# A change to a kernel

A Trainium2 kernel in raw Bass. Each change is traced through the code before it is run; then its result is given, and at the end why.

## The inputs

From the reference program:

~~~python
D_MODEL = 1024
BATCH = 1
SEQ = 512
DEPTH = 2
CTX_LEN = 256
GRID_W = 64
N_MOD = 9
D_FF = 2816
POOL_WINDOWS = (2, 4, 8, 16)
POOL_GROUP = 64
POOL_WIDTH = POOL_GROUP * len(POOL_WINDOWS)
MLA_HEADS = 4
MLA_NOPE = 64
MLA_ROPE = 32
MLA_V = 64
MLA_Q_RANK = 384
MLA_KV_RANK = 256
MLA_WIDTH = MLA_HEADS * MLA_V
DIFF_HEADS = 4
DIFF_DIM = 64
DIFF_V = 2 * DIFF_DIM
DIFF_WIDTH = DIFF_HEADS * DIFF_V
MIX_WIDTH = POOL_WIDTH + MLA_WIDTH + DIFF_WIDTH
IN_POOL = POOL_WIDTH
IN_MLA = MLA_Q_RANK + MLA_KV_RANK + MLA_ROPE
IN_DIFF = 3 * DIFF_HEADS * 2 * DIFF_DIM
IN_WIDTH = IN_POOL + IN_MLA + IN_DIFF
ROPE_BASE = 10000.0
Q_BLOCK = 128
EPS = 1e-6
kernel_name = "hymba_pool_mla_diff_macaron"
F32 = jnp.float32
_drawn_inputs = setup_inputs
def setup_inputs(seed: int = 0) -> dict:
    key = jax.random.key(seed)
    ks = iter(jax.random.split(key, 32))
    def nrm(shape, scale):
        return jax.random.normal(next(ks), shape, F32) * scale
    def gain(shape):
        return 1.0 + nrm(shape, 0.02)
    L = DEPTH
    return {
        "x": nrm((BATCH, SEQ, D_MODEL), 1.0),
        "c": nrm((BATCH, D_MODEL), 1.0),
        "ctx": nrm((BATCH, CTX_LEN, D_MODEL), 1.0),
        "c_ctx": nrm((D_MODEL,), 1.0),
        "w_mod": nrm((L, D_MODEL, N_MOD * D_MODEL), 0.5 * D_MODEL ** -0.5),
        "b_mod": nrm((L, N_MOD * D_MODEL), 0.01),
        "ffn1_norm": gain((L, D_MODEL)),
        "ffn1_w1": nrm((L, D_MODEL, D_FF), D_MODEL ** -0.5),
        "ffn1_w3": nrm((L, D_MODEL, D_FF), D_MODEL ** -0.5),
        "ffn1_w2": nrm((L, D_FF, D_MODEL), D_FF ** -0.5),
        "mix_norm": gain((L, D_MODEL)),
        "w_in": nrm((L, D_MODEL, IN_WIDTH), D_MODEL ** -0.5),
        "w_out": nrm((L, MIX_WIDTH, D_MODEL), MIX_WIDTH ** -0.5),
        "pool_w": nrm((L, len(POOL_WINDOWS), POOL_GROUP, POOL_GROUP), POOL_GROUP ** -0.5),
        "pool_scale": 1.0 + nrm((L, POOL_WIDTH), 0.1),
        "mla_q_norm": gain((L, MLA_Q_RANK)),
        "mla_w_uq": nrm((L, MLA_Q_RANK, MLA_HEADS * (MLA_NOPE + MLA_ROPE)), MLA_Q_RANK ** -0.5),
        "mla_kv_norm": gain((L, MLA_KV_RANK)),
        "mla_w_ukv": nrm((L, MLA_KV_RANK, MLA_HEADS * (MLA_NOPE + MLA_V)), MLA_KV_RANK ** -0.5),
        "diff_lambda": nrm((L, 4, DIFF_DIM), 0.1),
        "diff_subln": gain((L, DIFF_V)),
        "ffn2_norm": gain((L, D_MODEL)),
        "ffn2_w1": nrm((L, D_MODEL, D_FF), D_MODEL ** -0.5),
        "ffn2_w3": nrm((L, D_MODEL, D_FF), D_MODEL ** -0.5),
        "ffn2_w2": nrm((L, D_FF, D_MODEL), D_FF ** -0.5),
        "final_norm": gain((D_MODEL,)),
    }
def setup_inputs(seed=0):
    import zlib
    import numpy as np
    out = dict(_drawn_inputs(seed))
    spreads = {}
    factors = {'b_mod': 3.601,
     'ffn1_norm': 8.0,
     'mix_norm': 8.0,
     'pool_scale': 2.881,
     'mla_q_norm': 8.0,
     'mla_w_uq': 3.284,
     'mla_kv_norm': 8.0,
     'diff_lambda': 8.0,
     'diff_subln': 42.873,
     'ffn2_norm': 8.0,
     'final_norm': 7.956}
    for name, (base, spread) in spreads.items():
        noise = np.random.default_rng([zlib.crc32(name.encode()), seed]).standard_normal(out[name].shape)
        drawn = base * np.exp(spread * noise) if base else spread * noise
        out[name] = __import__('jax').numpy.asarray(drawn.astype(out[name].dtype))
    for name, factor in factors.items():
        out[name] = (out[name] * factor).astype(out[name].dtype)
    return out
~~~

## The kernel

This version passes the check below. Parts that the changes do not touch are left out, as marked.

~~~python
import math
from contextlib import ExitStack
import numpy as np
import concourse.bass as bass
from concourse import mybir
P = 128
D, SEQ, CTX, DEPTH = 1024, 512, 256, 2
TOK = SEQ + CTX
BLK = 512
TAIL = 320
SHIFT_AT = TOK
GRID_W = 64
# ... lines 13 to 20 left out
HEADS = 4
NOPE, ROPE, MV = 64, 32, 64
QR, KVR = 384, 256
DDIM = 64
# ... lines 25 to 33 left out
MOD_T = 2
# ... lines 35 to 42 left out
T_POOL, T_Q, T_KV, T_KR, T_DQ, T_DK, T_DV, T_IN = 0, 2, 5, 7, 8, 12, 16, 20
# ... lines 44 to 57 left out
    def add(layer, what, n, kt, ctx, arg=0):
        nonlocal base
        sweeps.append(dict(layer=layer, what=what, n=n, kt=kt, ctx=ctx, arg=arg, base=base))
# ... lines 61 to 79 left out
def mod_tile(w):
# ... lines 81 to 83 left out
    if w["layer"] == 1 and w["what"] == "ffn1_down" and w["arg"] == 0:
# ... lines 85 to 91 left out
    return w["what"] == "out" or w["what"].endswith("_down") and w["arg"] == GROUPS - 1
def steps_of(L):
    spans = [(0, SEQ, 0, TOK)] + ([(SEQ, CTX, SEQ, CTX)] if L < DEPTH - 1 else [])
    return [(2 * m + e, q0 + b * P, k0, nk) for m in range(HEADS // 2) for q0, nq, k0, nk in spans
            for b in range(nq // P) for e in range(2)]
def pieces_of(L):
# ... lines 98 to 106 stand in the diff
    return sum(1 for task in TASKS[:count] if task[2] == who)
SWAPPED = [T_DQ + h for h in range(HEADS)] + [T_DK + h for h in range(HEADS)] + [T_KR]
SWAP_SLOT = [0, 1, 2, 3, 4, 5, 6, 0, 3]
N_ACT, N_DVE = read_out("a", len(TASKS)), read_out("d", len(TASKS))
N_STEPS = [len(steps_of(i)) for i in range(DEPTH)]
N_PIECES = [len(pieces_of(i)) for i in range(DEPTH)]
N_SLOT = 4
IN_LATENT = 4
N_IN = sum(w["n"] for w in plan_sweeps() if w["layer"] == 0 and w["what"] == "in")
def units_before(w, what):
    return sum(v["n"] for v in plan_sweeps() if v["base"] < w["base"] and v["what"].endswith(what))
def mods_before(L):
    first = next(w["base"] for w in plan_sweeps() if w["layer"] == L and w["what"] == "in")
    return 2 + sum(1 for v in plan_sweeps() if v["base"] < first and mod_tile(v) is not None)
# ... lines 121 to 126 left out
def build(nc, t, out):
    SWEEPS = plan_sweeps()
    with ExitStack() as stack:
        def sb(name, cols, dt=F32, parts=P):
            return stack.enter_context(nc.sbuf_tensor(name, [parts, cols], dt))
        def sem(name):
            return stack.enter_context(nc.semaphore(name))
        def overlay(*specs):
            with ExitStack() as s:
                return [s.enter_context(nc.sbuf_tensor(n, [P, c], dt)) for n, c, dt in specs]
# ... lines 137 to 140 left out
        ident = sb("ident", P)
# ... lines 142 to 148 left out
        bias = [sb(f"bias{i}", 2) for i in range(2)]
# ... lines 150 to 156 left out
        neg_max = sb("neg_max", 3 * N_SLOT)
        exp_sum = sb("exp_sum", 3 * N_SLOT)
        inv_sum = sb("inv_sum", 3 * N_SLOT)
        sub_sum = sb("sub_sum", max(N_STEPS))
        rstd = sb("rstd", TOK)
        buf = [sb(f"buf{i}", TOK) for i in range(4)]
        act_buf, hid_buf, sq = buf[0], buf[1], buf[2:4]
        x_sum = buf[0]
        pool_c, pool_inv = buf[0][:, 0:SEQ], buf[1][:, 0:2 * N_COUNTS]
        rs_q, rs_kv = buf[2], buf[3]
        q_rot = buf[2]
        p_d, p_m = buf[2], buf[3]
        mod_w, mod_acc, *mod_part = overlay(("mod_w", KD * MOD_W, F32), ("mod_acc", 2 * MOD_W, F32),
                                            ("mod_part0", FG * 8 * MOD_T, F32), ("mod_part1", FG * 8 * MOD_T, F32))
        pool_a, pool_b = overlay(("pool_a", 2 * TOK, F32), ("pool_b", 2 * TOK, F32))
# ... lines 172 to 181 stand in the diff
        proj, v_mla = overlay(("proj", T_IN * TOK, F32), ("v_mla", (TOK // P) * 256, F32))
        x_tok, pro_shift, c_rows, rows, lam_row, silu_wide, scale_row = overlay(
            ("x_tok", (TOK // P) * D, F32), ("pro_shift", KD * D, F32), ("c_rows", P, F32), ("rows", 3 * P, F32),
            ("lam_row", DEPTH * 4 * DDIM, F32), ("silu_wide", KD * 32, F32), ("scale_row", D, F32))
        mod_rows = [x_tok[:, 0:D], scale_row]
        lam_prod = buf[0]
        x_ssq = sub_sum[:, 0:TOK // P]
        h_hi = sb("h_hi", FG * TOK, F32R)
        h_lo = sb("h_lo", FG * TOK, F32R)
        pt_d, squares, *pt_m = (proj[:, (T_DV + i) * TOK:(T_DV + i + 1) * TOK] for i in range(4))
        cos_d, sin_d = (v_tok[:, i * SEQ:(i + 1) * SEQ] for i in range(2))
        swapped = [v_mla[:, i * SEQ:(i + 1) * SEQ] for i in range(3)] + [v_tok[:, i * SEQ:(i + 1) * SEQ] for i in range(2, 6)]
        inv_rows = wk_n[:, 4 * MV:6 * MV]
        pair = [stack.enter_context(nc.psum_tensor(f"pair{i}", [P, 1024], F32)) for i in range(4)]
        raw_full = [sem(f"raw_full{s}") for s in range(2)]
        hi_ready = [sem(f"hi_ready{s}") for s in range(2)]
        lo_ready = [sem(f"lo_ready{s}") for s in range(2)]
        unit_done = [sem(f"unit_done{s}") for s in range(2)]
        pair_free = [sem(f"pair_free{s}") for s in range(2)]
        krope_full = sem("krope_full")
        c_full = sem("c_full")
# ... lines 203 to 218 left out
        tables_full = sem("tables_full")
# ... lines 220 to 240 left out
        silu_done = sem("silu_done")
        hid_ready = sem("hid_ready")
        in_done = [sem("in_done0"), sem("in_done1")]
        hhi_ready = sem("hhi_ready")
        row_freed = sem("row_freed")
# ... lines 246 to 251 stand in the diff
        kr_roped = sem("kr_roped")
        q_roped = sem("q_roped")
        lat_sq = sem("lat_sq")
        lat_sum = sem("lat_sum")
        lat_done = sem("lat_done")
        lat_log = sem("lat_log")
        lat_rstd = sem("lat_rstd")
        krot_out = sem("krot_out")
# ... lines 260 to 262 left out
        task_done = sem("task_done")
        out_act = sem("out_act")
        out_dve = sem("out_dve")
        pool_ready = sem("pool_ready")
        pool_chain = sem("pool_chain")
        s_ready = [sem(f"s_ready{s}") for s in range(3)]
        max_ready = [sem(f"max_ready{s}") for s in range(3)]
        exp_done = [sem(f"exp_done{s}") for s in range(3)]
# ... lines 271 to 279 left out
        o_diff = sem("o_diff")
        o_mla = sem("o_mla")
# ... lines 282 to 316 left out
        def tile(tensor, k, n=TOK, at=0):
            return tensor[:, bass.ds(k * TOK + at, n)]
# ... lines 319 to 325 left out
        def x_evicted(n):
            return sum(1 for m in range(n + 1) if (m in X_BY_ACT) == (n in X_BY_ACT))
# ... lines 328 to 332 left out
                [:, :, 256 + 2 * part:258 + 2 * part]
        def out_of(p, n):
            return [(0, SEQ, p[:, CTX:CTX + SEQ])] + [(SEQ, CTX, p[:, 0:CTX])] * (n == TOK)
        def norm_of(w):
            L = w["layer"]
# ... lines 338 to 346 stand in the diff
            i = 2 * (c % N_SLOT) + s if s < 2 else 2 * N_SLOT + c % N_SLOT
            return slice(i, i + 1)
        def acc_mla(L, c):
            return pair[1][:, TOK:1024] if c < N_STEPS[L] - 1 else pair[2][:, P:3 * P]
        def acc_diff(L, c):
            return pair[0][:, TOK:TOK + P] if c < N_STEPS[L] - 1 else pair[2][:, 0:P]
# ... lines 353 to 355 left out
        def x_gained_at(k, n=SEQ, at=0):
            return x_gained[:, k * SEQ + at:k * SEQ + at + n]
        def task_pair(a):
            return pair[TASKS[a][3]]
        def o_diff_at(h, at, n=P):
            return tile(proj, T_DQ + h, n, at)
        def o_mla_at(h, at, n=P):
# ... lines 363 to 367 left out
        def _(sp):
            sp.dma_start(c_rows[0:KD, :], as_rows(t["c"][0])).then_inc(c_full, 16)
            sp.dma_start(c_rows[KD:2 * KD, :], as_rows(t["c_ctx"])).then_inc(c_full, 16)
            sp.dma_start(ident[:, :], t["k_ident"]).then_inc(c_full, 16)
            def load_x(a):
                src = t["x"][0][a * P:(a + 1) * P, :] if a < SEQ // P else t["ctx"][0][a * P - SEQ:(a + 1) * P - SEQ, :]
                sp.dma_start(x_tok[:, a * D:(a + 1) * D], src).then_inc(x_full[a], 16)
# ... lines 375 to 379 left out
            def load_unit(w, i, s, first):
                if not (first and w["base"] == 0):
                    sp.wait_ge(lo_ready[s], w["base"] + i)
                dst = raw_w[s][:, 0:w["kt"] * P].rearrange("p (k c) -> p k c", c=P)
# ... lines 384 to 388 left out
                else:
                    sp.dma_start(dst, cols(w, i, s)).then_inc(raw_full[s], 16)
            def load_mod(w, i, before, L):
                if w["layer"] == 0 and w["what"] == "ffn2_up" and w["arg"] == 0 and isinstance(i, int):
                    sp.wait_ge(pv_diff, N_STEPS[0])
                if not (isinstance(before, int) and before == 0):
                    sp.wait_ge(mod_sum, 2 * KD * before)
# ... lines 396 to 398 left out
            def swap(L, j, s, n):
                sp.wait_ge(in_done[s], n)
                slot, half = SWAP_SLOT[j], (DDIM if j < 2 * HEADS else ROPE) // 2
                if slot > 2:
                    sp.wait_ge(pool_ready, 2 * (L + 1))
                if slot in SWAP_SLOT[:j]:
                    sp.wait_ge(roped, 2 * HEADS * L + SWAP_SLOT.index(slot) + 1)
                elif L:
                    sp.wait_ge(mla_out, N_PIECES[0])
                lo, hi = (0, P) if j < 2 * HEADS else (NOPE, NOPE + ROPE)
                for p in range(lo, hi, half):
                    sp.dma_start(swapped[slot][p:p + half, :],
                                  tile(proj, SWAPPED[j], SEQ)[p ^ half:(p ^ half) + half, :]).then_inc(swap_full[slot], 16)
# ... lines 412 to 425 left out
            for q, w in enumerate(SWEEPS):
# ... lines 427 to 432 left out
                if q == 0:
                    load_first_mod(0, pro_shift)
                if u0 is not None:
                    load_mod(w, 0, batches, 0 if u0 < UNITS_MOD else 1)
                if w["what"] == "in" and w["arg"] == T_DK:
                    sp.wait_ge(pool_ready, 2 * (w["layer"] + 1))
                    for dst, name in ((cos_d, "k_cos_d"), (sin_d, "k_sin_d")):
                        sp.dma_start(dst, t[name]).then_inc(tables_full, 16)
                cut = (UNITS_MOD - u0) // MOD_T if u0 is not None and u0 < UNITS_MOD < u0 + MOD_T * w["n"] else w["n"]
                if w["what"] == "in" and w["arg"] >= T_DK:
                    for s in range(2):
                        load_unit(w, 1, s, False)
                        swap_of(w, 1, s)
                    if w["arg"] == T_DV:
                        swap(w["layer"], 2 * HEADS, 1, N_IN * w["layer"] + IN_LATENT)
                for a, b in ((1, cut), (cut, w["n"])):
                    if a < b and not (w["what"] == "in" and w["arg"] >= T_DK):
                        with sp.Fori(a, b) as i:
# ... lines 451 to 456 left out
                if w["what"] == "in" and w["arg"] == 0:
                    sp.dma_start(pool_inv, t["k_pool_inv"]).then_inc(counts_full, 16)
                if w["what"] == "in" and w["arg"] == 6:
                    sp.wait_ge(poolw_zero, w["layer"] + 1)
                    for g in range(len(WINDOWS)):
                        e = 64 * (g % 2)
                        sp.dma_start(pool_w[e:e + 64, (g // 2) * P + e:(g // 2) * P + e + 64],
                                     t["pool_w"][w["layer"]][g]).then_inc(poolw_full, 16)
                if w["what"] == "in" and w["arg"] == T_DV:
                    L = w["layer"]
                    load_unit(SWEEPS[q + 1], 0, 0, True)
                    load_unit(SWEEPS[q + 1], 0, 1, True)
                    for s in range(2):
# ... lines 470 to 485 stand in the diff
                for e in range(2):
                    sp.wait_ge(fin_out[e], a + 1)
                sp.dma_start(out[0][a * P:(a + 1) * P, :], x_tok[:, a * D:(a + 1) * D]).then_inc(stored, 16)
            sp.wait_ge(stored, 16 * (SEQ // P))
        @block.tensor
        def _(pe):
            pe.wait_ge(c_full, 16 * 3)
            pe.transpose(pair[2][:, 0:2 * KD], c_rows[0:2 * KD, :], ident[0:2 * KD, 0:2 * KD]).then_inc(c_done, 1)
            def small_columns():
                pe.wait_ge(small_full, 16 * N_SMALL)
                pe.wait_ge(ones_ready, 1)
                for L in range(DEPTH):
                    pe.transpose(pair[3][:, L * P:L * P + UNITS_MOD], rows[0:UNITS_MOD, L * P:(L + 1) * P],
                                 ident[0:UNITS_MOD, 0:UNITS_MOD])
                pe.transpose(pair[3][:, 2 * P:2 * P + G_ROWS], rows[0:G_ROWS, 2 * P:3 * P], ident[0:G_ROWS, 0:G_ROWS])
# ... lines 501 to 555 left out
            def values_mla(L, c):
                h, at, k0, nk = steps_of(L)[c]
                last, st0 = N_STEPS[L] - 1, sum(N_STEPS[:L])
# ... lines 559 to 561 left out
                if c == last:
                    pe.wait_ge(o_diff, st0 + c + 1)
                else:
                    if st0 + c > 1:
                        pe.wait_ge(o_mla, (st0 + c) // 2)
                    pe.wait_ge(exp_done[1], st0 + c + 3)
# ... lines 568 to 577 left out
            def turn_diff(L, h, n):
                pe.wait_ge(scaled, L * HEADS + h + 1)
                if h >= 2:
                    pe.wait_ge(mix_ready, L * HEADS + h - 1)
                elif h == 1:
                    pe.wait_ge(mla_out, sum(N_PIECES[:L + 1]))
                else:
                    pe.wait_ge(pt_mla, sum(N_STEPS[:L + 1]))
# ... lines 586 to 588 left out
            def row(w, k, s, part=None, ends=(0, None)):
# ... lines 590 to 592 left out
                last = w["kt"] - 1 if ends[1] is None else ends[1]
# ... lines 594 to 669 left out
            def out_pair(w):
                L, n, st1 = w["layer"], width(w, 0), sum(N_STEPS[:w["layer"] + 1])
                last = N_STEPS[L] - 1
                open_slot(w, 0, 0, True)
                for s in range(2):
                    pe.wait_ge(exp_done[s], st1)
                pe.wait_ge(o_mla, st1 // 2 - 1)
                pe.wait_ge(o_diff, st1 - 1)
                pe.wait_ge(out_dve, L * N_DVE + 1)
                row(w, 0, 0)
                values_mla(L, last)
                pe.wait_ge(out_dve, L * N_DVE + 2)
# ... lines 682 to 685 left out
                pe.wait_ge(mla_out, sum(N_PIECES[:L]) + N_PIECES[L] // 2)
# ... lines 687 to 689 left out
                pe.wait_ge(mla_out, sum(N_PIECES[:L + 1]))
                row(w, 3, 0)
                for h in range(1, HEADS):
                    turn_diff(L, h, n)
                    pe.wait_ge(mix_ready, L * HEADS + h)
                    row(w, M_DIFF + h - 1, 0)
                    row(w, 2 + h, 1)
                pe.wait_ge(mix_ready, L * HEADS + HEADS)
# ... lines 698 to 759 left out
            def mixer(L):
                w_last = [w for w in SWEEPS if w["layer"] == L and w["what"] == "in"][-1]
# ... lines 762 to 766 left out
                def task_start(a):
                    before = [b for b in range(a) if TASKS[b][3] == TASKS[a][3]]
                    if before:
                        who = TASKS[before[-1]][2]
                        freed, each = (out_act, N_ACT) if who == "a" else (out_dve, N_DVE)
                        pe.wait_ge(freed, L * each + read_out(who, before[-1] + 1))
# ... lines 773 to 788 stand in the diff
                    dst = task_start(a)
                    if what == "pool":
                        for b, m in halves(nq_all):
# ... lines 792 to 799 stand in the diff
                        for e in range(2):
                            for k in range(2):
                                mm = pe.matmul(dst[:, e * 512:e * 512 + 256], tile(proj, T_KV + k, P, (2 * arg + e) * P),
                                               wk_v[:, k * 256:(k + 1) * 256], start=(k == 0), stop=(k == 1))
                    elif what == "kn":
                        for b, m in halves(TOK):
                            for k in range(2):
                                mm = pe.matmul(dst[:, b:b + m], wk_n[:, k * 256 + arg * P:k * 256 + (arg + 1) * P],
                                               tile(proj, T_KV + k, m, b), start=(k == 0), stop=(k == 1))
                    else:
                        for b, m in halves(nq_all):
                            for k in range(3):
                                lhs = (wq_n[:, k * 256 + arg * P:k * 256 + (arg + 1) * P] if arg < 2
                                       else wq_r[:, k * P:(k + 1) * P])
# ... lines 814 to 840 stand in the diff
                        pe.wait_ge(out_act, (L + 1) * N_ACT)
                        pe.wait_ge(q_roped, L + 1)
                        pe.wait_ge(krot_out, L + 1)
                    if st0 + c:
                        pe.wait_ge(exp_done[2], st0 + c)
                    for a, m in halves(nk):
                        mm = pe.matmul(pair[2][:, a:a + m], mla_q(h, P, at), mla_k(h, m, k0 + a), start=True, stop=True)
                    mm.then_inc(s_ready[2], 1)
                def transposes_diff(c):
# ... lines 850 to 852 left out
                    for a in range(steps[c][3] // P):
                        mm = pe.transpose(pair[3][:, a * P:(a + 1) * P], p_d[:, a * P:(a + 1) * P], ident[:, :])
                    mm.then_inc(t_diff, 1)
                def transposes_mla(c):
                    pe.wait_ge(exp_done[2], st0 + c + 1)
# ... lines 858 to 861 left out
                def values_diff(c):
                    h, at, k0, nk = steps[c]
                    pe.wait_ge(pt_diff, st0 + c + 1)
                    if c == n_steps - 1:
                        pe.wait_ge(exp_done[2], st0 + n_steps)
                    else:
                        if st0 + c:
                            pe.wait_ge(o_diff, st0 + c)
                        pe.wait_ge(exp_done[0], st0 + c + 2)
                    for a in range(nk // P):
                        kt = k0 // P + a
                        mm = pe.matmul(acc_diff(L, c), pt_d[:, a * P:(a + 1) * P],
                                       v_tok[:, kt * 512 + h * P:kt * 512 + (h + 1) * P],
# ... lines 875 to 881 stand in the diff
                    if c < n_steps:
                        scores_mla(c)
                    if c:
                        transposes_mla(c - 1)
                        values_diff(c - 1)
# ... lines 887 to 924 left out
        def _(act):
            def small(dst, src):
                act.dma_start(dst, src).then_inc(small_full, 16)
# ... lines 928 to 949 left out
            def split_hi(w, i, s, first):
                act.wait_ge(raw_full[s], (w["base"] + i + 1) * 16)
                if is_krope(w, s):
                    act.wait_ge(krope_full, 16 * (HEADS - 1) * (w["layer"] + 1))
                if not (first and w["base"] == 0):
                    act.wait_ge(unit_done[s], w["base"] + i)
                act.copy(hi_w[s][:, 0:w["kt"] * P], raw_w[s][:, 0:w["kt"] * P]).then_inc(hi_ready[s], 1)
# ... lines 957 to 967 left out
            def latent_rstd(L):
# ... lines 969 to 975 left out
                act.activation(rs_q[:, 0:m], rs_q[:, 0:m], ACT.Exp, scale=-0.5).then_inc(lat_rstd, 1)
# ... lines 977 to 979 left out
            def std(src, w_cols, n):
# ... lines 981 to 984 left out
                act.activation(rstd[:, 0:w_cols], rstd[:, 0:w_cols], ACT.Exp, scale=-0.5).then_inc(std_ready, 1)
            def shift_high(w):
                act.wait_ge(scale_ready, cnt["n"] // KD + 1)
                shift, _ = norm_of(w)
                act.copy(shift_cols(0), mod[:, shift:shift + 2 * KD].rearrange("p (k e) -> p k e", e=2))\
                   .then_inc(shift_hi, 1)
            def square_tok(n):
                a = X_ORDER[n]
                act.wait_ge(xt_done, n + 1)
                act.activation(x_tok[:, a * D:(a + 1) * D], x_tok[:, a * D:(a + 1) * D], ACT.Square,
                               accum_out=x_ssq[:, a:a + 1]).then_inc(ssq_ready, 1)
            def x_out(n):
                act.wait_ge(xt_done, n + 1)
                act.copy(x_by_token(X_ORDER[n]), turned_x(n)).then_inc(xt_out[0], 1)
# ... lines 999 to 1013 left out
            def norm_x(w_cols, w):
                if w is not None:
# ... lines 1016 to 1032 left out
                    elif w["base"] == 0:
# ... lines 1034 to 1042 left out
                        act.copy(mod_rows[0], pair[2][:, :]).then_inc(mrow_out[0], 1)
# ... lines 1044 to 1054 left out
                if w is not None and w["base"] == 0:
                    act.wait_ge(lam_ready, 1)
                    act.activation(lam_exp[:, :], lam_sum[:, :], ACT.Exp).then_inc(lam_ready, 1)
            def finish(w, i, s):
                n, what = w["base"] + i + 1, w["what"]
                parts = list(enumerate(halves(width(w, s))))
                if what.endswith("_up"):
                    if s == 0:
                        act.wait_ge(pair_free[0], n)
                        for e, (a, m) in parts:
                            ins = act.activation(act_buf[:, a:a + m], act_buf[:, a:a + m], ACT.Silu,
                                                 bias=bias[0][:, e:e + 1])
                        ins.then_inc(silu_done, 1)
                    else:
                        act.wait_ge(hid_ready, cnt["h"] + i + 1)
                        act.copy(tile(h_hi, i, width(w, 1)), hid_buf[:, 0:width(w, 1)]).then_inc(hhi_ready, 1)
# ... lines 1071 to 1083 left out
                        to = tile(proj, w["arg"] + 2 * i + s, m, a)
# ... lines 1085 to 1127 left out
                    cnt["n"] += KD
                if w["what"].endswith("_up"):
                    cnt["h"] += FG
            def mixer(L):
                w_last = [w for w in SWEEPS if w["layer"] == L and w["what"] == "in"][-1]
# ... lines 1133 to 1138 stand in the diff
                        act.wait_ge(task_done, L * len(TASKS) + a + 1)
                        g = L * G_LAYER + G_POOL + arg
                        act.activation(tile(n_hi, M_POOL + arg, nq_all), task_pair(a)[:, 0:nq_all], ACT.Identity,
# ... lines 1142 to 1156 stand in the diff
                    elif what == "uq" and arg == 2:
                        ins = act.activation(q_rot[:, 0:nq_all], src[:, 0:nq_all], ACT.Identity, scale=SC_MLA)
                    else:
                        of, m = (mla_k, TOK) if what == "kn" else (mla_q, nq_all)
                        for e in range(2):
# ... lines 1162 to 1178 stand in the diff
                    acc = acc_diff(L, c)
                    act.activation(o_diff_at(h, at), acc, ACT.Identity, scale=inv_sum[:, slot(c, 0)])
                    act.activation(squares[:, c % 6 * P:(c % 6 + 1) * P], acc, ACT.Square,
                                   scale=inv_sum[:, slot(c, 0)], accum_out=sub_sum[:, c:c + 1]).then_inc(o_diff, 1)
                def probabilities_mla(c):
                    nk = steps[c][3]
# ... lines 1185 to 1187 left out
                    act.copy(pt_m[c % 2][:, 0:nk], pair[3][:, 0:nk]).then_inc(pt_mla, 1)
                def turn_inverse(c):
                    act.wait_ge(pv_mla, (st0 + c + 1) // 2)
                    if st0 + c > 1:
                        act.wait_ge(o_mla, (st0 + c) // 2)
                    act.copy(inv_rows, acc_mla(L, c)[:, P:2 * P]).then_inc(inv_turned, 1)
                def high_mla(c):
                    h, at, k0, nk = steps[c]
# ... lines 1196 to 1208 stand in the diff
                    if c:
                        out_diff(c - 1)
                    if c < n_steps:
                        if c:
                            act.wait_ge(t_mla, st0 + c)
                        exponential(c, 2)
# ... lines 1215 to 1218 left out
                act.wait_ge(o_diff, st0 + n_steps)
                act.activation(sub_sum[:, 0:n_steps], sub_sum[:, 0:n_steps], ACT.Ln, bias=eps_col[:, 0:1],
                               scale=1.0 / DIFF_V).then_inc(sub_ready, 1)
                act.wait_ge(sub_ready, 2 * L + 1)
                act.activation(sub_sum[:, 0:n_steps], sub_sum[:, 0:n_steps], ACT.Exp, scale=-0.5).then_inc(sub_ready, 1)
                turn_inverse(n_steps - 1)
                high_mla(n_steps - 1)
                for h in range(HEADS):
                    act.wait_ge(turned_diff, L * HEADS + h + 1)
# ... lines 1228 to 1242 left out
            act.activation(fin_rstd, fin_sum, ACT.Ln, bias=eps_col[:, 0:1], scale=1.0 / D).then_inc(log_ready, 1)
            act.wait_ge(log_ready, cnt["std"] + 1)
            act.activation(fin_rstd, fin_rstd, ACT.Exp, scale=-0.5).then_inc(std_ready, 1)
# ... lines 1246 to 1251 left out
        def _(dve):
# ... lines 1253 to 1312 left out
            def shift_low(w):
                shift, _ = norm_of(w)
# ... lines 1315 to 1379 left out
            def finish(w, i, s):
# ... lines 1381 to 1383 left out
                if what.endswith("_up"):
                    dst = (act_buf, hid_buf)[s]
# ... lines 1386 to 1390 left out
                    dve.tensor_reduce(bias[s][:, :], bias_cols, AX.X, ALU.add).then_inc(pair_free[s], 1)
# ... lines 1392 to 1405 left out
                        dve.tensor_tensor(tile(proj, w["arg"] + 2 * i + s, m, a), src, rstd[:, a:a + m], ALU.mult)
# ... lines 1407 to 1442 left out
            def mod_add(w, i, k0, k1, ahead=0):
# ... lines 1444 to 1462 left out
                at = i * (8 * MOD_T)
# ... lines 1464 to 1466 left out
            def mod_evict(w):
# ... lines 1468 to 1472 left out
                bias = b_mod[:, u:u + MOD_T * n].rearrange("p (b m) -> p b m", m=MOD_T)
# ... lines 1474 to 1479 left out
                link(dve.tensor_scalar(gate[:, :], mod[:, c:c + 16], 1.0 if w["what"] == "out" else 0.5, None, ALU.mult))
# ... lines 1481 to 1555 left out
            def rope(L, j):
                slot, x_t, parts = SWAP_SLOT[j], tile(proj, SWAPPED[j], SEQ), slice(0, P)
                c, sn, done = cos_d, sin_d, roped
                if j == 2 * HEADS:
                    c, sn, done, parts = cos_m[:, :], sin_m[:, :], kr_roped, slice(NOPE, NOPE + ROPE)
                    dve.wait_ge(tabm_full, 16 * 3 * (L + 1))
                else:
                    dve.wait_ge(tables_full, 16 * 2 * (L + 1))
                per, at = ((128, 128 if j == HEADS + 3 else 64) if slot == 0 else (96, 96 if j == 2 * HEADS else 64) if slot == 3
                           else (64, 64))
                dve.wait_ge(swap_full[slot], per * L + at)
                dve.tensor_tensor(swapped[slot][parts, :], swapped[slot][parts, :], sn[parts, :], ALU.mult)
                link(dve.tensor_tensor(x_t[parts, :], x_t[parts, :], c[parts, :], ALU.mult))
                dve.tensor_tensor(x_t[parts, :], x_t[parts, :], swapped[slot][parts, :], ALU.add).then_inc(done, 1)
            def rotate_q(L, a, nq_all):
                dve.wait_ge(tabm_full, 16 * 3 * (L + 1))
                dve.wait_ge(task_done, L * len(TASKS) + a + 1)
# ... lines 1573 to 1580 stand in the diff
            def mixer(L):
                w_last = [w for w in SWEEPS if w["layer"] == L and w["what"] == "in"][-1]
                more = L < DEPTH - 1
                nq_all = TOK if more else SEQ
                for s in range(2):
                    dve.wait_ge(in_done[s], N_IN * (L + 1))
                split_lo(next(w for w in SWEEPS if w["layer"] == L and w["what"] == "out"), 0, 1)
                dve.wait_ge(pool_ready, 2 * (L + 1))
                for a, (what, arg, who, _) in enumerate(TASKS):
                    if what == "pool":
                        dve.wait_ge(pool_hi, 2 * L + arg + 1)
                        g = L * G_LAYER + G_POOL + arg
                        dve.scalar_tensor_tensor(out=tile(n_lo, M_POOL + arg, nq_all), in0=task_pair(a)[:, 0:nq_all],
                                                 scalar=gains[:, g:g + 1],
                                                 in1=tile(n_hi, M_POOL + arg, nq_all).bitcast(F32),
                                                 op0=ALU.mult, op1=ALU.subtract).then_inc(out_dve, 1)
# ... lines 1597 to 1599 left out
                steps, n_steps, st0 = steps_of(L), N_STEPS[L], sum(N_STEPS[:L])
                pieces, pc0 = pieces_of(L), sum(N_PIECES[:L])
                def maxima(c, s):
                    nk = steps[c][3]
                    dve.wait_ge(s_ready[s], st0 + c + 1)
                    dve.tensor_reduce(neg_max[:, slot(c, s)], pair[s][:, 0:nk], AX.X, ALU.max, negate=True)\
                       .then_inc(max_ready[s], 1)
                def combine_diff(c):
                    nk, i = steps[c][3], slot(c, 0).start
                    ratio = inv_sum[:, i + 1:i + 2]
                    for s in range(2):
                        dve.wait_ge(exp_done[s], st0 + c + 1)
# ... lines 1612 to 1617 left out
                def inverse_mla(c):
                    dve.wait_ge(exp_done[2], st0 + c + 1)
                    if st0 + c > 3:
                        dve.wait_ge(pv_mla, (st0 + c) // 2 - 1)
                    dve.reciprocal(inv_sum[:, slot(c, 2)], exp_sum[:, slot(c, 2)]).then_inc(inv_mla, 1)
                def scale_mla(c):
                    h, at, k0, nk = steps[c]
                    dve.wait_ge(inv_turned, (st0 + c + 1) // 2)
                    dve.tensor_tensor(o_mla_at(h, at), acc_mla(L, c)[:, 0:P], inv_rows, ALU.mult).then_inc(o_mla, 1)
                def low_mla(c):
                    h, at, k0, nk = steps[c]
# ... lines 1629 to 1633 left out
                for c in range(n_steps + 1):
                    if c < n_steps:
                        maxima(c, 0)
                    if c:
# ... lines 1638 to 1640 left out
                        dve.tensor_copy(pt_d[:, 0:steps[c - 1][3]], pair[3][:, 0:steps[c - 1][3]]).then_inc(pt_diff, 1)
# ... lines 1642 to 1652 left out
                def scale_diff(h):
                    mine = [c for c in range(n_steps) if steps[c][0] == h]
                    for c in mine:
                        at = steps[c][1]
# ... lines 1657 to 1660 left out
                for h in range(HEADS + 1):
# ... lines 1662 to 1665 left out
                    else:
                        dve.wait_ge(mhi_ready, L * HEADS + h)
# ... lines 1668 to 1689 left out
        def _(pool):
# ... lines 1691 to 1696 left out
            def window_sums(length, view, g):
                src, dst = pool_a, pool_b
                for level in range(1, 2 * g + 3):
# ... lines 1700 to 1704 left out
                    src, dst = dst, src
# ... lines 1706 to 1754 left out
def rope_tables(dim):
    n_axis = dim // 4
    at = np.arange(SEQ)
# ... lines 1758 to 1775 left out
def kernel(**inputs):
# ... lines 1777 to 1779 left out
    cos_m, sin_m, perm_m = rope_tables(ROPE)
    arrays = {f"in_{n}": np.ascontiguousarray(inputs[n]) for n in _INS}
    arrays.update(k_ident=np.eye(P, dtype=np.float32), k_perm_d=perm_d, k_perm_m=perm_m, k_cos_d=cos_d, k_sin_d=sin_d,
                  k_cos_m=cos_m, k_sin_m=sin_m, k_pool_inv=window_counts())
# ... lines 1784 to 1790 left out
~~~

## The check

Each version is built for the chip and then run in the instruction-level simulator with its race detector on. The run must end, and the outputs must be finite and agree with the reference within bounds. A version can fail by a data race, a semaphore race, a deadlock, NaN or inf, wrong values, a read of memory that it has not written, or a refusal by the build. The simulator fills memory that was never written with NaN and refuses most reads of bytes that still belong to an earlier tile.

## Change 1, to the kernel above

~~~diff
--- before.py
+++ after.py
@@ -98,9 +98,10 @@
     return [n for n, (h, at, k0, nk) in enumerate(steps_of(L)) if h % 2 and at // P % 2]
 def halves(n):
     return [(a, min(512, n - a)) for a in range(0, n, 512)]
-TASKS = [("pool", 0, "d", 2), ("pool", 1, "d", 0), ("v", 0, "a", 1), ("v", 1, "a", 3), ("vm", 0, "a", 1), ("vm", 1, "a", 3),
-         ("vm", 2, "a", 2), ("kn", 0, "a", 0), ("kn", 1, "a", 1), ("uq", 2, "a", 3), ("v", 2, "a", 2), ("v", 3, "a", 0),
-         ("qrope", 0, "d", 1), ("v", 4, "a", 2), ("v", 5, "a", 0), ("uq", 0, "a", 3), ("uq", 1, "a", 2)]
+TASKS = [("pool", 0, "d", 2), ("pool", 1, "d", 0), ("v", 0, "a", 1), ("uq", 2, "a", 3), ("kn", 0, "a", 2), ("kn", 1, "a", 0),
+         ("qrope", 0, "d", 1), ("uq", 0, "a", 3), ("uq", 1, "a", 2), ("vm", 0, "a", 0), ("vm", 1, "a", 1), ("vm", 2, "a", 3),
+         ("v", 1, "a", 2), ("v", 2, "a", 3)]
+FIRST_SCORES = ("v", 1)
 def task_at(what, arg):
     return next(a for a, task in enumerate(TASKS) if task[:2] == (what, arg))
 def read_out(who, count):
@@ -172,10 +173,11 @@
         v_tok = sb("v_tok", (TOK // P) * 512)
         sb("to_line", 160)
         pro_scale, = overlay(("pro_scale", KD * D, F32))
-        (_, wq_n, wq_r, _, mla_x, wk_n, wk_v, cos_m, sin_m, _, perm_m) = overlay(
+        (_, wq_n, wq_r, _, mla_x, wk_n, wk_v, cos_m, sin_m, _, perm_m, _, mla_qs) = overlay(
             ("pool_rows_hi", 2 * TOK, F32), ("wq_n", 3 * 256, F32), ("wq_r", 3 * P, F32), ("rest_hi", 3 * P, F32),
             ("mla_x", 2 * TOK, F32), ("wk_n", 512, F32), ("wk_v", 512, F32), ("cos_m", SEQ, F32), ("sin_m", SEQ, F32),
-            ("pool_rows_lo", 2 * TOK, F32), ("perm_m", P, F32))
+            ("pool_rows_lo", 2 * TOK, F32), ("perm_m", P, F32), ("mla_rows_lo", 2 * TOK - P, F32),
+            ("mla_qs", HEADS * TOK, F32))
         x_gained, = overlay(("x_gained", KD * SEQ, F32))
         n_hi = sb("n_hi", N_COLS, F32R)
         n_lo = sb("n_lo", N_COLS, F32R)
@@ -246,6 +248,7 @@
         h_ready = sem("h_ready")
         wk_full = sem("wk_full")
         wq_full = sem("wq_full")
+        wqr_full = sem("wqr_full")
         tabm_full = sem("tabm_full")
         swap_full = [sem(f"swap_full{i}") for i in range(7)]
         roped = sem("roped")
@@ -338,9 +341,9 @@
             chunk, gain = {"ffn1_up": (0, G_FFN1), "in": (3, G_MIX), "ffn2_up": (6, G_FFN2)}[w["what"]]
             return mod_col(L, chunk), L * G_LAYER + gain
         def mla_q(h, n, at=0):
-            return tile(proj, T_Q + h if h < 3 else T_KR, n, at)[0:NOPE + ROPE, :]
+            return tile(mla_qs, h, n, at)[0:NOPE + ROPE, :]
         def mla_k(h, n, at=0):
-            return (tile(proj, T_KV + h, n, at) if h < 2 else tile(mla_x, h - 2, n, at))[0:NOPE + ROPE, :]
+            return (tile(proj, T_POOL + h, n, at) if h < 2 else tile(mla_x, h - 2, n, at))[0:NOPE + ROPE, :]
         def mod_col(L, chunk):
             return (L * UNITS_MOD + chunk * KD) * 2
         def slot(c, s):
@@ -470,16 +473,17 @@
                         sp.wait_ge(unit_done[s], w["base"] + w["n"])
                     uq = t["mla_w_uq"][L].rearrange("(k p) (h c) -> p k h c", p=P, h=HEADS)
                     ukv = t["mla_w_ukv"][L].rearrange("(k p) (h c) -> p k h c", p=P, h=HEADS)
+                    for k in range(QR // P):
+                        sp.dma_start(wq_r[:, k * P:(k + 1) * P].rearrange("p (h c) -> p h c", h=HEADS),
+                                     uq[:, k, :, NOPE:NOPE + ROPE]).then_inc(wqr_full, 16)
+                    for dst, name in ((perm_m, "k_perm_m"), (cos_m, "k_cos_m"), (sin_m, "k_sin_m")):
+                        sp.dma_start(dst[:, :], t[name]).then_inc(tabm_full, 16)
                     for k in range(KVR // P):
                         sp.dma_start(wk_v[:, k * 256:(k + 1) * 256].rearrange("p (h c) -> p h c", h=HEADS),
                                      ukv[:, k, :, NOPE:NOPE + MV]).then_inc(wk_full, 16)
                         sp.dma_start(wk_n[:, k * 256:(k + 1) * 256].rearrange("p (h c) -> p h c", h=HEADS),
                                      ukv[:, k, :, 0:NOPE]).then_inc(wk_full, 16)
-                    for dst, name in ((perm_m, "k_perm_m"), (cos_m, "k_cos_m"), (sin_m, "k_sin_m")):
-                        sp.dma_start(dst[:, :], t[name]).then_inc(tabm_full, 16)
                     for k in range(QR // P):
-                        sp.dma_start(wq_r[:, k * P:(k + 1) * P].rearrange("p (h c) -> p h c", h=HEADS),
-                                     uq[:, k, :, NOPE:NOPE + ROPE]).then_inc(wq_full, 16)
                         sp.dma_start(wq_n[:, k * 256:(k + 1) * 256].rearrange("p (h c) -> p h c", h=HEADS),
                                      uq[:, k, :, 0:NOPE]).then_inc(wq_full, 16)
             for a in range(SEQ // P):
@@ -773,16 +777,41 @@
                     elif TASKS[a][3] < 2:
                         pe.wait_ge(pair_free[TASKS[a][3]], w_last["base"] + w_last["n"])
                     return task_pair(a)
+                steps = steps_of(L)
+                n_steps, st0 = N_STEPS[L], sum(N_STEPS[:L])
+                def scores_diff(c):
+                    h, at, k0, nk = steps[c]
+                    for s in range(2):
+                        if st0 + c:
+                            pe.wait_ge(exp_done[s], st0 + c)
+                    for a, m in halves(nk):
+                        if a and c >= 4:
+                            pe.wait_ge(o_mla, st0 // 2 + c // 2 - 1)
+                        if a and c >= 2:
+                            pe.wait_ge(o_diff, st0 + c - 1)
+                        for s in range(2):
+                            rows_s = slice(DDIM * s, DDIM * (s + 1))
+                            mm = pe.matmul(pair[s][:, a:a + m], tile(proj, T_DQ + h, P, at)[rows_s, :],
+                                           tile(proj, T_DK + h, m, k0 + a)[rows_s, :], start=True, stop=True)
+                            if a + m == nk:
+                                mm.then_inc(s_ready[s], 1)
                 for a, (what, arg, _, _) in enumerate(TASKS):
+                    if (what, arg) == FIRST_SCORES:
+                        pe.wait_ge(out_act, L * N_ACT + read_out("a", task_at("vm", 1) + 1))
+                        pe.wait_ge(out_dve, (L + 1) * N_DVE)
+                        pe.wait_ge(roped, 2 * HEADS * (L + 1))
+                        scores_diff(0)
                     if what == "v" and arg == 0:
                         for s in range(2):
                             pe.wait_ge(in_done[s], N_IN * (L + 1))
-                    if what == "vm" and arg == 0:
+                    if what == "kn" and arg == 0:
                         pe.wait_ge(wk_full, 16 * 4 * (L + 1))
                         pe.wait_ge(applied, 2 * L + 1)
                     if what == "uq" and arg == 2:
-                        pe.wait_ge(wq_full, 16 * 6 * (L + 1))
+                        pe.wait_ge(wqr_full, 16 * 3 * (L + 1))
                         pe.wait_ge(applied, 2 * L + 2)
+                    if what == "uq" and arg == 0:
+                        pe.wait_ge(wq_full, 16 * 3 * (L + 1))
                     if what == "qrope":
                         pe.wait_ge(tabm_full, 16 * 3 * (L + 1))
                         pe.wait_ge(out_act, L * N_ACT + read_out("a", task_at("uq", 2) + 1))
@@ -792,8 +821,10 @@
                             mm = pe.matmul(dst[:, b:b + m], pool_w[:, arg * P:(arg + 1) * P],
                                            tile(proj, T_POOL + arg, m, b), start=True, stop=True)
                     elif what == "v":
-                        for j in range(HEADS):
-                            mm = pe.transpose(dst[:, j * P:(j + 1) * P], tile(proj, T_DV + j, P, arg * P), ident[:, :])
+                        for e in range(2):
+                            for j in range(HEADS):
+                                mm = pe.transpose(dst[:, e * 512 + j * P:e * 512 + (j + 1) * P],
+                                                  tile(proj, T_DV + j, P, (2 * arg + e) * P), ident[:, :])
                     elif what == "qrope":
                         mm = pe.matmul(dst[:, 0:SEQ], perm_m[:, :], q_rot[:, 0:SEQ], start=True, stop=True)
                     elif what == "vm":
@@ -814,27 +845,6 @@
                                 mm = pe.matmul(dst[:, b:b + m], lhs, tile(proj, T_Q + k, m, b),
                                                start=(k == 0), stop=(k == 2))
                     mm.then_inc(task_done, 1)
-                pe.wait_ge(out_act, L * N_ACT + read_out("a", task_at("v", 5) + 1))
-                pe.wait_ge(out_dve, (L + 1) * N_DVE)
-                pe.wait_ge(roped, 2 * HEADS * (L + 1))
-                steps = steps_of(L)
-                n_steps, st0 = N_STEPS[L], sum(N_STEPS[:L])
-                def scores_diff(c):
-                    h, at, k0, nk = steps[c]
-                    for s in range(2):
-                        if st0 + c:
-                            pe.wait_ge(exp_done[s], st0 + c)
-                    for a, m in halves(nk):
-                        if a and c >= 4:
-                            pe.wait_ge(o_mla, st0 // 2 + c // 2 - 1)
-                        if a and c >= 2:
-                            pe.wait_ge(o_diff, st0 + c - 1)
-                        for s in range(2):
-                            rows_s = slice(DDIM * s, DDIM * (s + 1))
-                            mm = pe.matmul(pair[s][:, a:a + m], tile(proj, T_DQ + h, P, at)[rows_s, :],
-                                           tile(proj, T_DK + h, m, k0 + a)[rows_s, :], start=True, stop=True)
-                            if a + m == nk:
-                                mm.then_inc(s_ready[s], 1)
                 def scores_mla(c):
                     h, at, k0, nk = steps[c]
                     if c == 0:
@@ -875,7 +885,7 @@
                                        start=(a == 0), stop=(a == nk // P - 1))
                     mm.then_inc(pv_diff, 1)
                 for c in range(n_steps + 1):
-                    if c < n_steps:
+                    if 0 < c < n_steps:
                         scores_diff(c)
                     if c:
                         transposes_diff(c - 1)
@@ -1133,6 +1143,13 @@
                 more = L < DEPTH - 1
                 nq_all = TOK if more else SEQ
                 split_hi(next(w for w in SWEEPS if w["layer"] == L and w["what"] == "out"), 0, 1, True)
+                steps, n_steps, st0 = steps_of(L), N_STEPS[L], sum(N_STEPS[:L])
+                pieces = pieces_of(L)
+                def exponential(c, s):
+                    nk = steps[c][3]
+                    act.wait_ge(max_ready[s], st0 + c + 1)
+                    act.activation(buf[s if s < 2 else 3][:, 0:nk], pair[s][:, 0:nk], ACT.Exp, bias=neg_max[:, slot(c, s)],
+                                   accum_out=exp_sum[:, slot(c, s)]).then_inc(exp_done[s], 1)
                 act.wait_ge(pool_ready, 2 * (L + 1))
                 for a, (what, arg, who, _) in enumerate(TASKS):
                     if what == "pool":
@@ -1142,15 +1159,17 @@
                                        scale=gains[:, g:g + 1]).then_inc(pool_hi, 1)
                     if who != "a":
                         continue
-                    last = {"kn": 1, "uq": 1}.get(what, arg) if arg < 2 else arg
                     if what == "v" and arg == 0:
                         act.wait_ge(roped, 2 * HEADS * (L + 1))
-                    if what == "v" and arg == 2:
+                    if what == "v" and arg == 1:
                         act.wait_ge(kr_roped, L + 1)
-                    act.wait_ge(task_done, L * len(TASKS) + task_at(what, last) + 1)
+                        act.wait_ge(q_roped, L + 1)
+                    if what == "v" and arg:
+                        exponential(0, arg - 1)
+                    act.wait_ge(task_done, L * len(TASKS) + a + 1)
                     src = task_pair(a)
                     if what == "v":
-                        ins = act.copy(v_tok[:, arg * 512:(arg + 1) * 512], src[:, 0:512])
+                        ins = act.copy(v_tok[:, arg * 1024:(arg + 1) * 1024], src[:, :])
                     elif what == "vm":
                         ins = act.copy(v_mla[:, arg * 512:(arg + 1) * 512].rearrange("p (e c) -> p e c", e=2),
                                        src[:, :].rearrange("p (e c) -> p e c", e=2)[:, :, 0:256])
@@ -1162,17 +1181,11 @@
                             ins = act.activation(of(2 * arg + e, m)[0:NOPE, :], src[NOPE * e:NOPE * (e + 1), 0:m],
                                                  ACT.Identity, scale=SC_MLA if what == "uq" else 1.0)
                     ins.then_inc(out_act, 1)
-                    if what == "v" and arg == 5:
+                    if what == "kn" and arg == 1:
+                        act.wait_ge(kr_roped, L + 1)
                         for h in range(HEADS):
                             ins = act.copy(mla_k(h, TOK)[NOPE:, :], tile(proj, T_KR)[NOPE:NOPE + ROPE, :])
                         ins.then_inc(krot_out, 1)
-                steps, n_steps, st0 = steps_of(L), N_STEPS[L], sum(N_STEPS[:L])
-                pieces = pieces_of(L)
-                def exponential(c, s):
-                    nk = steps[c][3]
-                    act.wait_ge(max_ready[s], st0 + c + 1)
-                    act.activation(buf[s if s < 2 else 3][:, 0:nk], pair[s][:, 0:nk], ACT.Exp, bias=neg_max[:, slot(c, s)],
-                                   accum_out=exp_sum[:, slot(c, s)]).then_inc(exp_done[s], 1)
                 def out_diff(c):
                     h, at, k0, nk = steps[c]
                     act.wait_ge(pv_diff, st0 + c + 1)
@@ -1196,13 +1209,11 @@
                     act.wait_ge(o_mla, (st0 + c + 1) // 2)
                     act.copy(tile(n_hi, M_MLA + h // 2, 2 * P, at - P), o_mla_at(h, at - P, 2 * P)).then_inc(mla_hi, 1)
                 for c in range(n_steps + 1):
-                    if c == 0:
-                        act.wait_ge(q_roped, L + 1)
-                    if c < n_steps:
+                    if 0 < c < n_steps:
                         exponential(c, 0)
                     if c - 3 in pieces:
                         high_mla(c - 3)
-                    if c < n_steps:
+                    if 0 < c < n_steps:
                         exponential(c, 1)
                     if c and c % 2 == 0:
                         probabilities_mla(c - 1)
@@ -1573,8 +1584,6 @@
                 dve.tensor_tensor(buf[0][:, 0:SEQ], task_pair(a)[:, 0:SEQ], sin_m[:, :], ALU.mult).then_inc(out_dve, 1)
                 link(dve.tensor_tensor(buf[1][:, 0:SEQ], q_rot[:, 0:SEQ], cos_m[:, :], ALU.mult))
                 link(dve.tensor_tensor(q_rot[:, 0:SEQ], buf[0][:, 0:SEQ], buf[1][:, 0:SEQ], ALU.add))
-                dve.wait_ge(krot_out, L + 1)
-                dve.wait_ge(task_done, L * len(TASKS) + task_at("uq", 1) + 1)
                 for h in range(HEADS):
                     ins = dve.tensor_copy(mla_q(h, nq_all)[NOPE:, :], q_rot[h * ROPE:(h + 1) * ROPE, 0:nq_all])
                 ins.then_inc(q_roped, 1)
~~~

### Trace

1. The hunks, in order.
 - `TASKS` has 14 entries, and `FIRST_SCORES = ("v", 1)`.
 - The overlay gains `mla_rows_lo` and `mla_qs`; semaphore `wqr_full` is new.
 - `mla_q` moves to `mla_qs`, and `mla_k` for h < 2 moves to `T_POOL + h`.
 - SP loads wq_r and the tables first.
 - PE: `scores_diff(0)` moves before v1, each v task fills two banks, and weight waits change.
 - ACT: `exponential` is defined earlier, c = 0 runs before v1 and v2, and krot follows kn1.
 - DVE: `rotate_q` loses two waits.

2. Counts. The indices are pool0 0, pool1 1, v0 2, uq2 3, kn0 4, kn1 5, qrope 6, uq0 7, uq1 8, vm0 9, vm1 10, vm2 11, v1 12, v2 13. So N_ACT = 11 and N_DVE = 3. `out_pair` waits for `L * N_DVE + 1` and `+ 2`, which are still the two pool read-outs. Both sides derive their counts from these names.

3. Does the overlay fit, and what lies under it? Columns: pool_rows_hi 0-1536, wq_n to 2304, wq_r 2688, rest_hi 3072, mla_x 4608, wk_n 5120, wk_v 5632, cos_m 6144, sin_m 6656, pool_rows_lo 8192, perm_m 8320, mla_rows_lo 9728, mla_qs 12800. N_COLS is left out. If pool_rows_lo marks the first two tiles of n_lo, N_COLS is 6656, and the pair ends at 13312. Then mla_qs covers exactly n_lo tiles 4 to 7, the differential-head rows, and mla_rows_lo skips tiles 2 and 3. Low MLA pieces written in the loop miss mla_qs.

4. Can a differential low row overwrite live queries? The DVE loop over heads follows the step loop and waits for `mhi_ready`; ACT's matching loop waits for `turned_diff`, which PE gives in its later turns, after all scores_mla. The Trainium skill states that matmuls complete in program order, so those query reads are over.

5. Who writes mla_qs before scores_mla? ACT uq0 and uq1 write rows 0-63 of heads 0-3, and `rotate_q` writes rows 64-95 over nq_all. scores_mla(0) waits for `out_act` (L+1)*11 and `q_roped`. In layer 1 only 512 columns are written, and the query blocks reach only 512. Every read byte has a writer.

6. `rotate_q` lost `krot_out` and task_done of uq1. The first protected T_KR, where query head 3 used to go; the second protected T_Q, which uq matmuls still read. Its copies now go to mla_qs, so neither source is overwritten. Its buf[0] and buf[1] scratch returns under the next item.

7. ACT now runs `exponential(0, 0)` before v1's copy, writing buf[0], and `exponential(0, 1)` before v2's, writing buf[1]. Before v1 it waits for `q_roped`, raised by the last DVE copy of rotate_q after its reads of both buffers. The chain is covered.

8. mla_k(0) and mla_k(1) now lie in proj tiles 0 and 1. PE's pool matmuls read these tiles as tasks 0 and 1. ACT's kn0 eviction waits for task_done 5, and ACT waited for `pool_ready`. T_KV stays intact for vm0 to vm2. Does `o_mla_at` use T_POOL? Its body is left out; the printed lines do not show where MLA outputs live. If it did, outputs would overwrite keys, but T_Q is an equally possible home. This stays the largest uncertainty.

9. krot copies proj T_KR rows 64-95 into all four keys after kn1, once `kr_roped` is met. The old rotate_q waited for krot_out, which needed kr_roped, so the DVE roped the key before rotate_q. Moving the wait earlier on ACT cannot wait on rotate_q. scores_mla(0) still waits for `krot_out`.

10. v_tok copies. v0 writes 0-1024, the cos_d and sin_d bytes, after `roped`. v1 writes 1024-2048, swap slots 3 and 4, after `kr_roped`. v2 writes 2048-3072, slots 5 and 6. vm writes v_mla, slots 0-2, after roped. Six blocks of 512 are all filled by three copies.

11. PSUM reuse. v0 takes both banks of pair[1] after `pair_free[1]`. uq2 is the first user of pair[3], after `applied` 2L+2; the latent statistics are consumed by then. kn0 on pair[2] waits for pool0's DVE read-out, kn1 on pair[0] for pool1's, and qrope on pair[1] for v0's. uq0 waits for uq2, uq1 for kn0, vm0 for kn1, vm1 for qrope, vm2 for uq0, v1 for uq1, v2 for vm2. Each transpose stays inside one bank: e*512 + j*128.

12. Early scores write pair[0] and pair[1], columns 0-767. The wait `read_out("a", 11)` is 8, covering vm0 and vm1; `out_dve` (L+1)*3 covers qrope's read; `roped` covers inputs. In layer 1 `exp_done` >= st0 covers the old steps. c = 0 is skipped later on both PE and ACT, so s_ready and exp_done keep one increment per step.

13. Is there a cycle? PE issues scores_diff(0) after vm2. ACT reaches v1 after vm2 and waits for max_ready[0]. DVE, after rotate_q, does maxima(0,0), needing only s_ready[0]. v2 on ACT needs maxima(0,1), printed only in part of the loop, but combine_diff needs both exponentials and scores_mla(0) needs v2. The old ACT order also ran both exponentials before exponential 2, so maxima(0,1) comes before any DVE wait on exponential 2. PE's v1 and v2 wait only for uq1 and vm2. No cycle appears.

14. Loads: wqr_full gets 3 increments of 16 per layer, wq_full 3 and wk_full 4, and PE waits for 16*3, 16*3 and 16*4. uq2 uses only wq_r; uq0 uses wq_n; vm uses wk_v after kn's wait. All are full counts, as the Trainium skill asks of DMA completion.

15. The riskiest new access is ACT's key write into T_POOL. Task_done 5 closes its conflict with the pool matmuls; the unseen home of o_mla is the residual risk. No printed line yields a failure, so the forecast is a pass.

Verdict before the run: it passes the check (chance of passing: 72 in 100).

### Result

The version passed the check.

## Why change 1 passed

A near version failed with a data race:

~~~text
RaceCondition: Single-core race (core 0)
WRITE(wq_r) without proper synchronization with prior op WRITE(v_tok) that updates tables_full to 32, but this WRITE only waited on tables_full >= 0. Both are SDMA packets (numbered per (queue, engine) ring, over the whole run, in the order their producers registered them): prior is packets on HWDGE queue of SP (qSPDynamicHW) engines 0,1,2,3,4,5,6,7,8,9,10,11,12,13,14,15 (#134 on engine 0); current is packets on HWDGE queue of SP (qSPDynamicHW) engines 0,1,2,3,4,5,6,7,8,9,10,11,12,13,14,15 (#139 on engine 0): same ring (engine 0), but no packet from #134 up to (not including) #139 carries DMB  [cut]
[cut]
~~~

From that version to this one (the hunks that bear on the fault; 4 others are left out):

~~~diff
--- before.py
+++ after.py
@@ -170,13 +170,13 @@
         mod_w, mod_acc, *mod_part = overlay(("mod_w", KD * MOD_W, F32), ("mod_acc", 2 * MOD_W, F32),
                                             ("mod_part0", FG * 8 * MOD_T, F32), ("mod_part1", FG * 8 * MOD_T, F32))
-        wq_n, wq_r, wk_n, wk_v = overlay(("wq_n", 3 * 256, F32), ("wq_r", 3 * P, F32), ("wk_n", 512, F32), ("wk_v", 512, F32))
         pool_a, pool_b = overlay(("pool_a", 2 * TOK, F32), ("pool_b", 2 * TOK, F32))
         v_tok = sb("v_tok", (TOK // P) * 512)
         sb("to_line", 160)
         pro_scale, = overlay(("pro_scale", KD * D, F32))
-        (_, _, mla_x, inv_space, _, cos_m, sin_m, _, perm_m, _, mla_qs) = overlay(
-            ("pool_rows_hi", 2 * TOK, F32), ("mla_rows_hi", 2 * TOK, F32), ("mla_x", 2 * TOK, F32), ("inv_space", 512, F32),
-            ("rest_hi", 512, F32), ("cos_m", SEQ, F32), ("sin_m", SEQ, F32), ("pool_rows_lo", 2 * TOK, F32),
-            ("perm_m", P, F32), ("mla_rows_lo", 2 * TOK - P, F32), ("mla_qs", 4 * TOK, F32))
+        (_, wq_n, wq_r, _, mla_x, wk_n, wk_v, cos_m, sin_m, _, perm_m, _, mla_qs) = overlay(
+            ("pool_rows_hi", 2 * TOK, F32), ("wq_n", 3 * 256, F32), ("wq_r", 3 * P, F32), ("rest_hi", 3 * P, F32),
+            ("mla_x", 2 * TOK, F32), ("wk_n", 512, F32), ("wk_v", 512, F32), ("cos_m", SEQ, F32), ("sin_m", SEQ, F32),
+            ("pool_rows_lo", 2 * TOK, F32), ("perm_m", P, F32), ("mla_rows_lo", 2 * TOK - P, F32),
+            ("mla_qs", HEADS * TOK, F32))
         x_gained, = overlay(("x_gained", KD * SEQ, F32))
         n_hi = sb("n_hi", N_COLS, F32R)
@@ -441,17 +442,4 @@
                     for dst, name in ((cos_d, "k_cos_d"), (sin_d, "k_sin_d")):
                         sp.dma_start(dst, t[name]).then_inc(tables_full, 16)
-                    L = w["layer"]
-                    uq = t["mla_w_uq"][L].rearrange("(k p) (h c) -> p k h c", p=P, h=HEADS)
-                    ukv = t["mla_w_ukv"][L].rearrange("(k p) (h c) -> p k h c", p=P, h=HEADS)
-                    for k in range(KVR // P):
-                        sp.dma_start(wk_v[:, k * 256:(k + 1) * 256].rearrange("p (h c) -> p h c", h=HEADS),
-                                     ukv[:, k, :, NOPE:NOPE + MV]).then_inc(wk_full, 16)
-                        sp.dma_start(wk_n[:, k * 256:(k + 1) * 256].rearrange("p (h c) -> p h c", h=HEADS),
-                                     ukv[:, k, :, 0:NOPE]).then_inc(wk_full, 16)
-                    for k in range(QR // P):
-                        sp.dma_start(wq_r[:, k * P:(k + 1) * P].rearrange("p (h c) -> p h c", h=HEADS),
-                                     uq[:, k, :, NOPE:NOPE + ROPE]).then_inc(wq_full, 16)
-                        sp.dma_start(wq_n[:, k * 256:(k + 1) * 256].rearrange("p (h c) -> p h c", h=HEADS),
-                                     uq[:, k, :, 0:NOPE]).then_inc(wq_full, 16)
                 cut = (UNITS_MOD - u0) // MOD_T if u0 is not None and u0 < UNITS_MOD < u0 + MOD_T * w["n"] else w["n"]
                 if w["what"] == "in" and w["arg"] >= T_DK:
@@ -484,6 +472,19 @@
                     for s in range(2):
                         sp.wait_ge(unit_done[s], w["base"] + w["n"])
+                    uq = t["mla_w_uq"][L].rearrange("(k p) (h c) -> p k h c", p=P, h=HEADS)
+                    ukv = t["mla_w_ukv"][L].rearrange("(k p) (h c) -> p k h c", p=P, h=HEADS)
+                    for k in range(QR // P):
+                        sp.dma_start(wq_r[:, k * P:(k + 1) * P].rearrange("p (h c) -> p h c", h=HEADS),
+                                     uq[:, k, :, NOPE:NOPE + ROPE]).then_inc(wqr_full, 16)
                     for dst, name in ((perm_m, "k_perm_m"), (cos_m, "k_cos_m"), (sin_m, "k_sin_m")):
                         sp.dma_start(dst[:, :], t[name]).then_inc(tabm_full, 16)
+                    for k in range(KVR // P):
+                        sp.dma_start(wk_v[:, k * 256:(k + 1) * 256].rearrange("p (h c) -> p h c", h=HEADS),
+                                     ukv[:, k, :, NOPE:NOPE + MV]).then_inc(wk_full, 16)
+                        sp.dma_start(wk_n[:, k * 256:(k + 1) * 256].rearrange("p (h c) -> p h c", h=HEADS),
+                                     ukv[:, k, :, 0:NOPE]).then_inc(wk_full, 16)
+                    for k in range(QR // P):
+                        sp.dma_start(wq_n[:, k * 256:(k + 1) * 256].rearrange("p (h c) -> p h c", h=HEADS),
+                                     uq[:, k, :, 0:NOPE]).then_inc(wq_full, 16)
             for a in range(SEQ // P):
                 for e in range(2):
~~~

The easiest break is where the MLA weights land and when SP writes them. Here `wq_r` is columns 2304 to 2688 of the overlay that shares its bytes with `n_hi`, and the loads stand after `sp.wait_ge(unit_done[s], w["base"] + w["n"])` for both slots. The last input sweep has then finished with those operands.

The near version put the four weight tensors in an overlay of their own. From the code, the overlay, `pool_a`/`pool_b` and `v_tok` start at one base. `wq_r` takes columns 768 to 1152 there, while `sin_d` is `v_tok` 512 to 1024. The loads were issued right after the two table DMAs, with no wait between. The message names this clash: WRITE(wq_r) after the WRITE(v_tok) that brings `tables_full` to 32, waited only to 0. Packets #134 and #139 lie five apart, which likely fits four `wk` loads between.

A wait on `tables_full` alone would still overwrite the sine table before the ropes read it (not run).

The rule is in the message and in the skill's DMA page: a DMA that writes or reads bytes which an earlier DMA on its queue writes is not ordered behind it, so a wait must stand between. Once the swaps and ropes are done, the mixer overwrites `v_tok` only from ACT, after `roped` and then `kr_roped`.

On a chip. No chip run of this version is shown, and a pass in the simulator leaves that open.

The trace in hindsight. The forecast was right. Steps 7, 8, 10, 11 and 12 closed real risks: scratch reuse, keys in `T_POOL`, table and swap overwrites, and bank turnover; their counts hold (11, 3, 8, `task_done` 5).

Step 14 counted the loads but did not ask what stood under their destinations or quote the `unit_done` wait, the guard that the near version bears on.

Step 3 is loose in "mla_rows_lo skips tiles 2 and 3": it has 1408 columns, and `perm_m` takes the first 128 of tile 2; together they span the two tiles, so the start of `mla_qs` at tile 4 stands.

Left-out lines or guesses carried N_COLS in step 3, the home of `o_mla_at` in step 8, the latent statistics in step 11 and the place of maxima(0,1) in step 13. The result settles the last three for the simulator.

To carry over. When weight loads are moved to another overlay or issued earlier, work out which live tensors share those columns, and find a wait on the issuing engine that follows both their last write and their last read.
